# A change to a kernel

A Trainium2 kernel in raw Bass. Each change is traced through the code before it is run; then its result is given, and at the end why.

## The inputs

From the reference program:

~~~python
D_MODEL = 1024
BATCH = 1
SEQ = 1024
DEPTH = 1
DEC_BATCH = 1
DEC_SEQ = 1024
PAST_LEN = 128
MIX_WIDTH = D_MODEL
ATTN_WIDTH = MIX_WIDTH // 2
POOL_WIDTH = MIX_WIDTH - ATTN_WIDTH
HEAD_DIM = 64
N_HEADS = ATTN_WIDTH // HEAD_DIM
N_KV_HEADS = 2
GQA_GROUP = N_HEADS // N_KV_HEADS
KV_WIDTH = N_KV_HEADS * HEAD_DIM
ROT_PAIRS = HEAD_DIM // 4
ROPE_THETA = 10000.0
GRID_W = 64
Q_BLOCK = 128
POOL_WINDOWS = (2, 4, 8, 16)
N_POOL_GROUPS = len(POOL_WINDOWS)
POOL_GROUP_W = POOL_WIDTH // N_POOL_GROUPS
IN_WIDTH = ATTN_WIDTH + 2 * KV_WIDTH + POOL_WIDTH
N_EXPERTS = 16
CAPACITY_FACTOR = 2
D_FF = 2048
LN_EPS = 1e-5
RMS_EPS = 1e-6
ALPHA = (2.0 * DEPTH) ** 0.25
BETA = (8.0 * DEPTH) ** -0.25
kernel_name = "hybrid_attn_pool_ec_moe_encoder"
_drawn_inputs = setup_inputs
def setup_inputs(seed: int = 0) -> dict:
    key = jax.random.key(seed)
    ks = jax.random.split(key, 20)
    f32 = jnp.float32
    nrm = lambda k, shape, s: jax.random.normal(k, shape, f32) * s
    return {
        "x_prompt": jax.random.normal(ks[0], (BATCH, SEQ, D_MODEL), f32),
        "x_sample": jax.random.normal(ks[1], (DEC_BATCH, DEC_SEQ, D_MODEL), f32),
        "ln_in_g": 1.0 + nrm(ks[2], (D_MODEL,), 0.02),
        "ln_in_b": nrm(ks[3], (D_MODEL,), 0.02),
        "w_in": nrm(ks[4], (DEPTH, D_MODEL, IN_WIDTH), D_MODEL ** -0.5),
        "q_norm_g": 1.0 + nrm(ks[5], (DEPTH, HEAD_DIM), 0.02),
        "k_norm_g": 1.0 + nrm(ks[6], (DEPTH, HEAD_DIM), 0.02),
        "w_pool": nrm(ks[7], (DEPTH, N_POOL_GROUPS, POOL_GROUP_W, POOL_GROUP_W), POOL_GROUP_W ** -0.5),
        "pool_scale": 1.0 + nrm(ks[8], (DEPTH, POOL_WIDTH), 0.02),
        "w_out": nrm(ks[9], (DEPTH, MIX_WIDTH, D_MODEL), BETA * MIX_WIDTH ** -0.5),
        "ln1_g": 1.0 + nrm(ks[10], (DEPTH, D_MODEL), 0.02),
        "ln1_b": nrm(ks[11], (DEPTH, D_MODEL), 0.02),
        "w_router": nrm(ks[12], (DEPTH, D_MODEL, N_EXPERTS), D_MODEL ** -0.5),
        "w_gate": nrm(ks[13], (DEPTH, N_EXPERTS, D_MODEL, D_FF), D_MODEL ** -0.5),
        "w_up": nrm(ks[14], (DEPTH, N_EXPERTS, D_MODEL, D_FF), D_MODEL ** -0.5),
        "w_down": nrm(ks[15], (DEPTH, N_EXPERTS, D_FF, D_MODEL), BETA * D_FF ** -0.5),
        "ln2_g": 1.0 + nrm(ks[16], (DEPTH, D_MODEL), 0.02),
        "ln2_b": nrm(ks[17], (DEPTH, D_MODEL), 0.02),
    }
def setup_inputs(seed=0):
    import zlib
    import numpy as np
    out = dict(_drawn_inputs(seed))
    spreads = {}
    factors = {'ln_in_b': 2.867,
     'q_norm_g': 8.0,
     'k_norm_g': 8.0,
     'pool_scale': 7.677,
     'ln1_g': 2.688,
     'ln1_b': 2.755,
     'ln2_g': 2.855,
     'ln2_b': 2.874}
    for name, (base, spread) in spreads.items():
        noise = np.random.default_rng([zlib.crc32(name.encode()), seed]).standard_normal(out[name].shape)
        drawn = base * np.exp(spread * noise) if base else spread * noise
        out[name] = __import__('jax').numpy.asarray(drawn.astype(out[name].dtype))
    for name, factor in factors.items():
        out[name] = (out[name] * factor).astype(out[name].dtype)
    return out
~~~

## The kernel

This version passes the check below. Parts that the changes do not touch are left out, as marked.

~~~python
import numpy as np
from contextlib import ExitStack
import concourse.bass as bass
from concourse import mybir
def encoder_layer(nc, x, ln_in_g, ln_in_b, w_in, qk_gain, w_pool, pool_scale, w_out, ln1_g, ln1_b, w_router,
                  w_gate, w_up, w_down, ln2_g, ln2_b, rope_cos, rope_sin, pool_edge, eye, out):
    f32, f32r, u32 = mybir.dt.float32, mybir.dt.float32r, mybir.dt.uint32
    ALU, ACT, AX = mybir.AluOpType, mybir.ActivationFunctionType, mybir.AxisListType
    P = 128
    TOK, D = x.shape
    GROUPS = 2
    SEQ = TOK // GROUPS
    KD = D // P
    HD = 64
    HEADS, KVH = 8, 2
# ... lines 16 to 20 left out
    PAD = max(WINDOWS) // 2
    NW = len(WINDOWS)
    E, _, F = w_gate.shape
    KF = F // P
    CAP = 2 * SEQ // E
    LN_EPS, RMS_EPS, ALPHA = 1e-5, 1e-6, 2.0 ** 0.25
    TILES = TOK // P
    GT = SEQ // P
    def dram(name, shape, dt=f32):
        return nc.dram_tensor(name, shape, dt, kind="Internal").ap()
# ... lines 31 to 37 stand in the diff
    ctx = ExitStack()
    with ctx:
        def sem(name):
            return ctx.enter_context(nc.semaphore(name))
        def alloc(stack):
# ... lines 43 to 52 stand in the diff
            body(0, True, False)
            with eng.Fori(1, n - 1) as i:
                body(i, False, False)
            body(n - 1, False, True)
        sb = alloc(ctx)
# ... lines 58 to 67 left out
        sb, pb = alloc(sa), palloc(sa)
        PAIRS = TILES // 2
# ... lines 70 to 83 left out
        qkv = sb("qkv", [P, 2, KVH, KVC])
# ... lines 85 to 93 left out
        sb = alloc(keep)
        SLOTS = KVH * GROUPS
        QH = HEADS // KVH
        QC = QH * HD
        PAIR_H = QH // 2
        mix_at = sb("mix_at", [P, KVH, PAIR_H, TOK])
        mix_pl = sb("mix_pl", [P, NW, TOK])
        sB = ExitStack()
        sb, pb = alloc(sB), palloc(sB)
# ... lines 103 to 113 stand in the diff
        prob = sb("prob", [P, 2, SEQ])
        pt_h = sb("pt_h", [P, 2, GT, QB], f32r)
        pt_l = sb("pt_l", [P, 2, GT, QB], f32r)
        o_hl = sb("o_hl", [P, 2, QB])
        at_tok = sb("at_tok", [P, GT, 2 * HD])
        nmax = sb("nmax", [P, 2])
        rsum = sb("rsum", [P, 2 * GT])
        rinv = sb("rinv", [P, 2 * GT])
        ident_r = sb("ident_r", [P, P], f32r)
# ... lines 123 to 129 left out
        ps_s = [pb(f"ps_s{i}", [P, SEQ]) for i in range(2)]
        ps_t = [pb(f"ps_t{i}", [P, 4, P]) for i in range(2)]
        ps_pv = pb("ps_pv", [P, 512])
        ps_m = pb("ps_m", [P, 4, P])
        sB.close()
        sc = ExitStack()
        sb, pb = alloc(sc), palloc(sc)
# ... lines 137 to 163 left out
        sb, pb = alloc(se), palloc(se)
# ... lines 165 to 180 left out
        GOFF = 32
# ... lines 182 to 205 left out
        scat = [sem(f"scat{g}") for g in range(GROUPS)]
        sf = ExitStack()
        sb = alloc(sf)
        FR = 4
# ... lines 210 to 222 left out
        def used(e, c):
            if c < NUP:
                return gu_done, KF * e + 2 * (c // 2) + 2
# ... lines 226 to 233 stand in the diff
        m_full, m_free = sem("m_full"), sem("m_free")
        u_in, m_ready, pm_done, pl_ready = sem("u_in"), sem("m_ready"), sem("pm_done"), sem("pl_ready")
        pool_self = sem("pool_self")
# ... lines 237 to 263 stand in the diff
        win_hi, win_lo = sem("win_hi"), sem("win_lo")
        var_ready, sd_ready, xln_ready = sem("var_ready"), sem("sd_ready"), sem("xln_ready")
        xln_st = [sem(f"xln_st{i}") for i in range(2)]
        xt_done, xt_hi, xt_lo = sem("xt_done"), sem("xt_hi"), sem("xt_lo")
        q_done, kv_done, u_done = sem("q_done"), sem("kv_done"), sem("u_done")
        ss_ready, rms_sd = sem("ss_ready"), sem("rms_sd")
# ... lines 270 to 276 stand in the diff
        block = ctx.enter_context(nc.Block())
        @block.sync
        def _(sp):
            sp.dma_start(xin[:, 0, :], x[0:P, :]).then_inc(x_in[0], 16)
            sp.dma_start(xin[:, 1, :], x[P:2 * P, :]).then_inc(x_in[1], 16)
            for dst, src in ((ident[:, :], eye), (gain_b[:, 0, :], ln_in_g), (gain_b[:, 1, :], ln_in_b),
# ... lines 283 to 285 left out
                sp.dma_start(dst, src).then_inc(const_in, 16)
            for k in range(KD):
                if k >= RAW:
# ... lines 289 to 295 stand in the diff
                    rows = [bass.ds(at(sp, j * (2 * P) + k * P), P) for k in range(4)] if not (last_b and hf == 1) else \
                        [bass.ds(j * (2 * P) + k * P, P) for k in range(2)]
                    for tt in range(2):
                        sp.wait_ge(xln_ready, 2 * j + tt + 1)
                        sp.dma_start(xln_d[rows[tt], :], xln[:, tt, :]).then_inc(xln_st[tt], 16)
                        if not (last_b and hf == 1):
                            sp.dma_start(xin[:, tt, :], x[rows[2 + tt], :]).then_inc(x_in[tt], 16)
                    for tt in range(2):
                        sp.wait_ge(v_ready, 2 * j + tt + 1)
# ... lines 305 to 317 stand in the diff
                             (edge_t[:, :, :, :], pool_edge.rearrange("p (w s n) -> p w s n", w=NW, s=2)),
# ... lines 319 to 333 stand in the diff
                sp.dma_start(dst, src).then_inc(c_const, 16)
            for k in range(KM):
# ... lines 336 to 340 left out
            def stage_c(b, first, last_b):
                rows = [bass.ds(at(sp, (2 * b + k) * P), P) for k in range(2 if last_b else 4)]
                for sl in range(2):
                    i = 2 * b + sl
                    if not last_b:
                        sp.wait_ge(r_ready, 2 * i + 2)
                        sp.dma_start(res[:, sl, :], xln_d[rows[2 + sl], :]).then_inc(res_in[sl], 16)
                    sp.wait_ge(h_ready, i + 1)
                    sp.dma_start(h_d[rows[sl], :], hid[:, sl, :]).then_inc(h_st[sl], 16)
                    sp.wait_ge(acc_ready, i + 1)
                    sp.dma_start(acc_d[rows[sl], :], acc[:, sl, :]).then_inc(acc_st[sl], 16)
# ... lines 352 to 388 left out
        def _(pe):
            def stage_a(b, first, last_b):
                for hf in range(2):
# ... lines 392 to 404 left out
                    for tt in range(2):
# ... lines 406 to 408 left out
                        for ps, c0, c1, done in ((ps_q, 0, AW, q_done), (ps_kv, AW, QKVW, kv_done)):
# ... lines 410 to 412 left out
                            for k in range(KD):
# ... lines 414 to 417 left out
                                for n, (a, w) in enumerate(((xt_h, win_h), (xt_h, win_l), (xt_l, win_h))):
                                    last = nc.tensor.matmul(ps[:, 0:c1 - c0], a[:, hf, k, t], w[:, k, c0:c1],
                                                            start=k == 0 and n == 0, stop=k == KD - 1 and n == 2)
                            last.then_inc(done, 1)
                    for cp in range(2):
                        if not start:
                            pe.wait_ge(u_ready, 2 * j - 1 + cp)
                        for c in range(2):
                            c0 = QKVW + (2 * cp + c) * P
                            for k in range(KD):
                                for n, (w, a) in enumerate(((win_h, xt_h), (win_h, xt_l), (win_l, xt_h))):
                                    last = nc.tensor.matmul(ps_u[cp][:, c, :], w[:, k, c0:c0 + P], a[:, hf, k, :],
                                                            start=k == 0 and n == 0, stop=k == KD - 1 and n == 2)
                        last.then_inc(u_done, 1)
            steps(pe, PAIRS // 2, stage_a)
# ... lines 433 to 468 stand in the diff
                        if not (first and t == 0):
                            pe.wait_ge(pt_lo, 2 * (NSTEP * s + t) + r - 1)
                        for c in range(4):
                            k = 4 * r + c
                            last = nc.tensor.transpose(ps_t[r][:, c, :], prob[:, t % 2, k * P:(k + 1) * P], ident[:, :])
                        last.then_inc(t_done, 1)
# ... lines 475 to 481 stand in the diff
                        for n, pt in enumerate((pt_h, pt_l)):
                            last = nc.tensor.matmul(ps_pv[:, 0:QB], v_hl[:, k, :], pt[:, b % 2, k, :],
                                                    start=k == 0 and n == 0, stop=k == GT - 1 and n == 1)
                    last.then_inc(pv_done, 1)
                def add_halves(b):
                    pe.wait_ge(o_ready, NQB * s + b + 1)
                    m_turn(("add", b))
                    for c in range(2):
                        last = nc.tensor.matmul(ps_m[:, c, 0:HD], o_hl[:, b % 2, c * P:(c + 1) * P], ident2[:, :],
                                                start=True, stop=True)
                    last.then_inc(m_full, 1)
                def back(b):
                    m_turn(("back", b))
                    for c in range(2):
# ... lines 496 to 520 stand in the diff
                if n >= 2:
                    pe.wait_ge(pl_ready, n - 1)
                for c in range(SEQ // 512):
                    last = nc.tensor.matmul(ps_s[n % 2][:, c * 512:(c + 1) * 512], wp_sb[:, w, :],
                                            mix_pl[:, w, g * SEQ + c * 512:g * SEQ + (c + 1) * 512], start=True, stop=True)
                last.then_inc(pm_done, 1)
            stage_end(pe, 2)
            pe.wait_ge(c_const, 48)
            def out_proj(i, sl, c, start, first_tile):
# ... lines 530 to 533 left out
                for k in range(KM):
                    if first_tile and c == 0:
                        pe.wait_ge(wo_lo, k + 1)
                    cols = slice(c * 512, (c + 1) * 512)
                    for n, (a, w) in enumerate(((mx_h, wo_h), (mx_h, wo_l), (mx_l, wo_h))):
                        last = nc.tensor.matmul(ps_o[sl][:, cols], a[:, sl, k, :], w[:, k, cols],
                                                start=k == 0 and n == 0, stop=k == KM - 1 and n == 2)
                last.then_inc(o_done, 1)
# ... lines 542 to 635 left out
        def _(act):
            act.wait_ge(eps_set, 1)
            def ln_in_sd(j):
                for tt in range(2):
                    act.wait_ge(var_ready, 2 * j + tt + 1)
                    nc.scalar.activation(sd[:, tt, :], mv[:, tt, 1:2], ACT.Sqrt, bias=eps[:, 0:1]).then_inc(sd_ready, 1)
            def stage_a(b, first, last_b):
                for hf in range(2):
                    j = 2 * b + hf
                    start = first and hf == 0
                    for tt in range(2):
# ... lines 647 to 650 left out
                        nc.scalar.activation(xt_h[:, hf, :, tt * P:(tt + 1) * P], ps_xt[tt][:, :, :], ACT.Copy).then_inc(xt_hi, 1)
                    for tt in range(2):
# ... lines 653 to 655 left out
                            act.wait_ge(ss_ready, i)
                        nc.scalar.activation(sq[:, 0:AW], ps_q[:, :], ACT.Square)
# ... lines 658 to 664 stand in the diff
                        nc.scalar.activation(rn[:, tt, 0:HEADS + KVH], ss[:, tt, 0:HEADS + KVH], ACT.Sqrt,
                                             bias=eps[:, 1:2], scale=1.0 / HD).then_inc(rms_sd, 1)
                    if not (last_b and hf == 1):
                        ln_in_sd(j + 1)
                    row = at(act, j * (2 * P))
                    for cp in range(2):
# ... lines 671 to 673 left out
                        nc.scalar.activation(ust[:, hf, 2 * cp:2 * cp + 2, :], ps_u[cp][:, :, :], ACT.Copy).then_inc(u_ready, 1)
                    act.wait_ge(u_ready, 2 * j + 2)
                    act.dma_start(ut_d[:, :, bass.ds(row, 2 * P)].rearrange("w p t -> p w t"),
                                  ust[:, hf, :, :]).then_inc(u_st[hf], 16)
            ln_in_sd(0)
            for k in range(KD):
                act.wait_ge(win_in[k % RAW], 16 * (k // RAW + 1))
                nc.scalar.activation(win_h[:, k, :], win_raw[:, k % RAW, :], ACT.Copy).then_inc(win_hi, 1)
# ... lines 682 to 712 stand in the diff
                        act.wait_ge(t_done, 2 * (NSTEP * s + t) + r + 1)
                        if t % 2 == 0 and r == 0 and not (first and b < 2):
# ... lines 715 to 750 stand in the diff
                act.wait_ge(b_const, 80)
                nc.scalar.activation(mix_pl[:, w, g * SEQ:(g + 1) * SEQ], ps_s[n % 2][:, :], ACT.Identity,
                                     scale=psc[:, w:w + 1]).then_inc(pl_ready, 1)
            stage_end(act, 2)
            def mix_hi(i, sl, start):
                if not start:
                    act.wait_ge(o_done, 2 * i - 2)
                cols = bass.ds(at(act, i * P), P)
                nc.scalar.activation(mx_h[:, sl, 0:NW, :], mix_at.rearrange("p v j t -> p (v j) t")[:, :, cols], ACT.Copy)
                nc.scalar.activation(mx_h[:, sl, NW:KM, :], mix_pl[:, :, cols], ACT.Copy).then_inc(mx_hi, 1)
            mix_hi(0, 0, True)
            for k in range(KM):
                act.wait_ge(wo_in[k % 2], 16 * (k // 2 + 1))
                nc.scalar.activation(wo_h[:, k, :], wo_raw[:, k % 2, :], ACT.Copy).then_inc(wo_hi, 1)
            def logit_copy(i):
                act.wait_ge(l_done, i + 1)
                nc.scalar.activation(logits[:, bass.ds(i, 1), :], ps_l[:, 0:E].unsqueeze(1), ACT.Copy).then_inc(l_ready, 1)
            def ht_copy(i, start):
# ... lines 769 to 771 left out
                nc.scalar.activation(ht[:, :, :], ps_ht[:, :, :], ACT.Copy).then_inc(ht_ready, 1)
# ... lines 773 to 835 left out
        def _(dve):
# ... lines 837 to 863 left out
            def stage_a(b, first, last_b):
                for hf in range(2):
                    j = 2 * b + hf
                    start = first and hf == 0
                    for tt in range(2):
                        i = 2 * j + tt
                        dve.wait_ge(xt_hi, i + 1)
                        nc.vector.tensor_tensor(xt_l[:, hf, :, tt * P:(tt + 1) * P], ps_xt[tt][:, :, :],
                                                xt_h[:, hf, :, tt * P:(tt + 1) * P].bitcast(f32), ALU.subtract).then_inc(xt_lo, 1)
                    for tt in range(2):
# ... lines 874 to 876 left out
                        nc.vector.reduce_sum(ss[:, tt, 0:H], sq[:, :].rearrange("p (h c) -> p h c", c=HD), axis=AX.X).then_inc(ss_ready, 1)
# ... lines 878 to 885 left out
                        nc.vector.tensor_tensor(qn[:, tt, AW:QKW].rearrange("p (h c) -> p h c", c=HD),
                                                ps_kv[:, 0:KVW].rearrange("p (h c) -> p h c", c=HD),
                                                rn[:, tt, HEADS:H].unsqueeze(2).to_broadcast([P, KVH, HD]),
# ... lines 889 to 893 left out
            ln_in_apply(0, True)
            for k in range(KD):
# ... lines 896 to 913 stand in the diff
                        dve.wait_ge(pt_hi, 2 * (NSTEP * s + t) + r + 1)
# ... lines 915 to 938 stand in the diff
                dve.wait_ge(mx_hi, i + 1)
                nc.vector.tensor_tensor(mx_l[:, sl, 0:NW, :], mix_at.rearrange("p v j t -> p (v j) t")[:, :, cols],
                                        mx_h[:, sl, 0:NW, :].bitcast(f32), ALU.subtract)
                nc.vector.tensor_tensor(mx_l[:, sl, NW:KM, :], mix_pl[:, :, cols],
                                        mx_h[:, sl, NW:KM, :].bitcast(f32), ALU.subtract).then_inc(mx_lo, 1)
            mix_lo(0, 0)
            for k in range(KM):
                dve.wait_ge(wo_hi, k + 1)
                nc.vector.tensor_tensor(wo_l[:, k, :], wo_raw[:, k % 2, :], wo_h[:, k, :].bitcast(f32),
                                        ALU.subtract).then_inc(wo_lo, 1)
# ... lines 949 to 1065 left out
        def _(pool):
            pool.wait_ge(const_in, 96)
            def stage_a(b, first, last_b):
                for hf in range(2):
                    j = 2 * b + hf
                    start = first and hf == 0
                    for tt in range(2):
# ... lines 1073 to 1080 left out
                        for s in range(2):
                            sn = sin_t[:, bass.ds(i, 1), :].rearrange("p t (a s c) -> p t a s c", s=2, c=16)[:, :, :, s, :]
# ... lines 1083 to 1085 left out
                        cs = cos_t[:, bass.ds(i, 1), :]
                        nc.gpsimd.tensor_tensor(qn3, qn3, cs.to_broadcast([P, H, HD]), ALU.mult)
# ... lines 1088 to 1094 stand in the diff
                                                           rot[:, c0:c1].rearrange("p (v c) -> p v c", v=KVH), ALU.add)
                        last.then_inc(roped, 1)
            steps(pool, PAIRS // 2, stage_a)
            stage_end(pool, 1)
            nc.gpsimd.memset(upad[:, 0:PAD], 0.0)
            nc.gpsimd.memset(upad[:, PAD + SEQ:], 0.0)
            def split_q(n):
                s, h = divmod(n, QH)
# ... lines 1103 to 1109 stand in the diff
                nc.gpsimd.tensor_tensor(q_hl[:, n % 2, :, HD:P], q, q_hl[:, n % 2, :, 0:HD].bitcast(f32),
                                        ALU.subtract).then_inc(q_split, 1)
            def pool_window(n):
                g, w = divmod(n, NW)
                if n:
                    pool.wait_ge(m_ready, n)
                pool.dma_start(upad[:, PAD:PAD + SEQ], ut_d[w, :, g * SEQ:(g + 1) * SEQ]).then_inc(u_in, 16)
                pool.wait_ge(u_in, 16 * n + 16)
                src, n_in, width = upad, SEQ + 2 * PAD, 1
                for k in range(w + 1):
# ... lines 1120 to 1123 left out
                    src, width = dst, 2 * width
# ... lines 1125 to 1191 left out
    rows = lambda v: np.ascontiguousarray(np.broadcast_to(v, (128, v.shape[-1])))
# ... lines 1193 to 1195 left out
    col = np.tile(np.arange(grid_w), seq // grid_w).astype(np.float32)[:, None] * inv.astype(np.float32)
# ... lines 1197 to 1229 left out
~~~

## The check

Each version is built for the chip and then run in the instruction-level simulator with its race detector on. The run must end, and the outputs must be finite and agree with the reference within bounds. A version can fail by a data race, a semaphore race, a deadlock, NaN or inf, wrong values, a read of memory that it has not written, or a refusal by the build. The simulator fills memory that was never written with NaN and refuses most reads of bytes that still belong to an earlier tile.

## Change 1, to the kernel above

~~~diff
--- before.py
+++ after.py
@@ -31,7 +31,8 @@
     xln_d = dram("xln_d", (TOK, D))
     KVC = AW // KVH + 2 * HD
     q_d = dram("q_d", (KVH * TOK, AW // KVH))
-    kv_d = dram("kv_d", (KVH * TOK, 2 * HD))
+    k_d = dram("k_d", (KVH * TOK, HD))
+    v_d = dram("v_d", (KVH * TOK, HD))
     ut_d = dram("ut_d", (NW, P, TOK))
     h_d = dram("h_d", (TOK, D))
     acc_d = dram("acc_d", (TOK, D))
@@ -43,10 +44,6 @@
             return lambda name, shape, dt=f32: stack.enter_context(nc.sbuf_tensor(name, shape, dt))
         def palloc(stack):
             return lambda name, shape, dt=f32: stack.enter_context(nc.psum_tensor(name, shape, dt))
-        def some_steps(eng, n, body):
-            body(0, True)
-            with eng.Fori(1, n) as i:
-                body(i, False)
         def at(eng, value):
             return value if isinstance(value, int) else eng.snap(value)
         def steps(eng, n, body):
@@ -103,11 +100,12 @@
         QB = 2 * P
         NQB = QH * SEQ // QB
         q_raw = sb("q_raw", [P, GT, QC])
-        kv_raw = sb("kv_raw", [P, GT, 2 * HD])
+        k_raw = sb("k_raw", [P, GT, HD])
+        v_raw = sb("v_raw", [P, GT, HD])
         kd_h = sb("kd_h", [P, GT, P], f32r)
         kd_l = sb("kd_l", [P, GT, P], f32r)
-        kt_h = sb("kt_h", [P, SEQ], f32r)
-        kt_l = sb("kt_l", [P, SEQ], f32r)
+        kt_h = sb("kt_h", [P, 2 * SEQ], f32r)
+        kt_l = sb("kt_l", [P, 2 * SEQ], f32r)
         v_hl = sb("v_hl", [P, GT, P], f32r)
         q_hl = sb("q_hl", [P, 2, GT, P], f32r)
         qt_hl = sb("qt_hl", [P, 2, SEQ], f32r)
@@ -226,8 +224,8 @@
             return dn_done, (KF // 2) * e + (c - NUP) + 1
         stage_over = sem("stage_over")
         ident_ready = sem("ident_ready")
-        b_const, q_in, kv_in = sem("b_const"), sem("q_in"), sem("kv_in")
-        k_hi, kv_split = sem("k_hi"), sem("kv_split")
+        b_const, q_in, k_in, v_in = sem("b_const"), sem("q_in"), sem("k_in"), sem("v_in")
+        k_hi, k_split, v_hi, v_split = sem("k_hi"), sem("k_split"), sem("v_hi"), sem("v_split")
         q_split = sem("q_split")
         s_done, max_ready, exp_ready, t_done = sem("s_done"), sem("max_ready"), sem("exp_ready"), sem("t_done")
         pt_hi, pt_lo, pv_done, o_ready = sem("pt_hi"), sem("pt_lo"), sem("pv_done"), sem("o_ready")
@@ -237,27 +235,41 @@
         def stage_end(eng, n):
             eng.drain().then_inc(stage_over, 1)
             eng.wait_ge(stage_over, 5 * n)
-        turns = [("K", 0, r) for r in range(GT // 4)] + [("K", 1, r) for r in range(GT // 4)]
-        turns += [("Q", 0, r) for r in range(GT // 4)]
         NSTEP = QH * GT
+        k_turn_at = {6: (0, 0), 8: (0, 1), 22: (1, 0), 24: (1, 1)}
         q_turn_at = {3: 0, 5: 1}
-        def after_step(t):
-            pv = t // 2 - 1 if t % 2 == 0 and 2 <= t <= NSTEP else None
-            add = (t - 3) // 2 if t % 2 == 1 and 3 <= t <= NSTEP + 1 else None
-            back = (t - 4) // 2 if t % 2 == 0 and 4 <= t <= NSTEP + 2 else None
+        def before_step(t, last):
+            found = []
+            if t in k_turn_at and not last:
+                found.append(("K", *k_turn_at[t]))
+            if t < NSTEP and t % GT in q_turn_at and not (last and t // GT + 1 == QH):
+                found.append(("Q", (t // GT + 1) % QH, q_turn_at[t % GT]))
+            return found
+        def after_step(t, start):
+            pv = t // 2 - 1 if t % 2 == 0 else None
+            add = (t - 3) // 2 if t % 2 == 1 else None
+            back = (t - 4) // 2 if t % 2 == 0 and t >= 2 else None
             if back is not None and (back // (NQB // QH)) % 2 == 0:
                 back = None
-            return pv, add, back
-        for t in range(NSTEP + 3):
-            pv, add, back = after_step(t)
-            if t < NSTEP and t % GT in q_turn_at and t // GT + 1 < QH:
-                turns.append(("Q", t // GT + 1, q_turn_at[t % GT]))
-            if add is not None:
-                turns.append(("add", add))
-            if back is not None:
-                turns.append(("back", back))
-        turn = {what: n for n, what in enumerate(turns)}
-        TURNS = len(turns)
+            return tuple(None if b is not None and b < 0 and start else b for b in (pv, add, back))
+        def turns_of(last):
+            found = []
+            for t in range(NSTEP + (3 if last else 0)):
+                found += before_step(t, last)
+                _, add, back = after_step(t, False)
+                found += [("add", add)] if add is not None else []
+                found += [("back", back)] if back is not None else []
+            return {what: n for n, what in enumerate(found)}
+        turn_mid, turn_last = turns_of(False), turns_of(True)
+        TURNS = len(turn_mid)
+        first_turns = [("K", 0, 0), ("K", 0, 1), ("K", 1, 0), ("K", 1, 1), ("Q", 0, 0), ("Q", 0, 1)]
+        TURN0 = len(first_turns) - 2
+        def turn_no(s, last, what):
+            return TURNS * s + TURN0 + (turn_last if last else turn_mid)[what]
+        def q_turn(s, first, last, h):
+            if h == 0:
+                return len(first_turns) - 1 if first else turn_no(s - 1, False, ("Q", 0, 1))
+            return turn_no(s, last, ("Q", h, 1))
         const_in = sem("const_in")
         x_in = [sem(f"x_in{i}") for i in range(2)]
         win_in = [sem(f"win_in{i}") for i in range(RAW)]
@@ -270,7 +282,8 @@
         qn_ready, v_ready, roped = sem("qn_ready"), sem("v_ready"), sem("roped")
         u_ready = sem("u_ready")
         q_st = [sem(f"q_st{i}") for i in range(2)]
-        kv_st = [sem(f"kv_st{i}") for i in range(2)]
+        k_st = [sem(f"k_st{i}") for i in range(2)]
+        v_st = [sem(f"v_st{i}") for i in range(2)]
         u_st = [sem(f"u_st{i}") for i in range(2)]
         eps_set = sem("eps_set")
         stage_a_read = sem("stage_a_read")
@@ -289,7 +302,8 @@
                     sp.wait_ge(win_lo, k - RAW + 1)
                 sp.dma_start(win_raw[:, k % RAW, :], w_in[k * P:(k + 1) * P, :]).then_inc(win_in[k % RAW], 16)
             q_t = q_d.rearrange("(v t) c -> v t c", v=KVH)
-            kv_t = kv_d.rearrange("(v t) c -> v t c", v=KVH)
+            k_t = k_d.rearrange("(v t) c -> v t c", v=KVH)
+            v_t = v_d.rearrange("(v t) c -> v t c", v=KVH)
             def stage_a(b, first, last_b):
                 for hf in range(2):
                     j = 2 * b + hf
@@ -305,13 +319,16 @@
                         sp.wait_ge(roped, 2 * j + tt + 1)
                         sp.dma_start(q_t[:, rows[tt], :].rearrange("v p c -> p v c"),
                                      qkv[:, tt, :, 0:KVC - 2 * HD]).then_inc(q_st[tt], 16)
-                        sp.dma_start(kv_t[:, rows[tt], :].rearrange("v p c -> p v c"),
-                                     qkv[:, tt, :, KVC - 2 * HD:KVC]).then_inc(kv_st[tt], 16)
+                        sp.dma_start(k_t[:, rows[tt], :].rearrange("v p c -> p v c"),
+                                     qkv[:, tt, :, KVC - 2 * HD:KVC - HD]).then_inc(k_st[tt], 16)
+                        sp.dma_start(v_t[:, rows[tt], :].rearrange("v p c -> p v c"),
+                                     qkv[:, tt, :, KVC - HD:KVC]).then_inc(v_st[tt], 16)
             steps(sp, PAIRS // 2, stage_a)
             for tt in range(2):
                 sp.wait_ge(xln_st[tt], 16 * PAIRS)
                 sp.wait_ge(q_st[tt], 16 * PAIRS)
-                sp.wait_ge(kv_st[tt], 16 * PAIRS)
+                sp.wait_ge(k_st[tt], 16 * PAIRS)
+                sp.wait_ge(v_st[tt], 16 * PAIRS)
                 sp.wait_ge(u_st[tt], 8 * PAIRS)
             stage_end(sp, 1)
             for dst, src in ((ident2[0:HD, :], eye[0:HD, 0:HD]), (ident2[HD:P, :], eye[0:HD, 0:HD]),
@@ -319,15 +336,30 @@
                              (wp_sb[:, :, :], w_pool.rearrange("w c d -> c w d")),
                              (psc[:, :], pool_scale)):
                 sp.dma_start(dst, src).then_inc(b_const, 16)
-            def stage_b(s, first):
+            def load_k(s, first):
                 rows = bass.ds(at(sp, s * SEQ), SEQ)
                 if not first:
-                    sp.wait_ge(kv_split, 4 * s)
-                sp.dma_start(kv_raw[:, :, :], kv_d[rows, :].rearrange("(t p) c -> p t c", p=P)).then_inc(kv_in, 16)
+                    sp.wait_ge(k_split, 2 * s)
+                sp.dma_start(k_raw[:, :, :], k_d[rows, :].rearrange("(t p) c -> p t c", p=P)).then_inc(k_in, 16)
+            def load_v(s, first):
+                rows = bass.ds(at(sp, s * SEQ), SEQ)
+                if not first:
+                    sp.wait_ge(v_split, s)
+                sp.dma_start(v_raw[:, :, :], v_d[rows, :].rearrange("(t p) c -> p t c", p=P)).then_inc(v_in, 16)
+            def load_q(s, first):
+                rows = bass.ds(at(sp, s * SEQ), SEQ)
                 if not first:
                     sp.wait_ge(q_split, QH * s)
                 sp.dma_start(q_raw[:, :, :], q_d[rows, :].rearrange("(t p) c -> p t c", p=P)).then_inc(q_in, 16)
-            some_steps(sp, SLOTS, stage_b)
+            load_k(0, True)
+            load_q(0, True)
+            load_v(0, True)
+            def stage_b(s, first, last_s):
+                if not last_s:
+                    load_k(s + 1, False)
+                    load_v(s + 1, False)
+                    load_q(s + 1, False)
+            steps(sp, SLOTS, stage_b)
             stage_end(sp, 2)
             for dst, src in ((wr_sb[:, :, :], w_router.rearrange("(k p) e -> p k e", p=P)),
                              (gain_b[:, 0, :], ln1_g), (gain_b[:, 1, :], ln1_b)):
@@ -433,36 +465,42 @@
             stage_end(pe, 1)
             pe.wait_ge(b_const, 80)
             pe.wait_ge(ident_ready, 1)
-            def stage_b(s, first):
+            def through_m(number, what, s):
+                if what[0] == "K":
+                    _, lo, r = what
+                    src = (kd_h, kd_l)[lo]
+                    pe.wait_ge(k_split, 2 * s + 2)
+                else:
+                    _, h, r = what
+                    src = q_hl[:, h % 2, :, :]
+                    pe.wait_ge(q_split, QH * s + h + 1)
+                if not isinstance(number, int) or number > 0:
+                    pe.wait_ge(m_free, number)
+                for c in range(4):
+                    last = nc.tensor.transpose(ps_m[:, c, :].bitcast(f32r), src[:, 4 * r + c, :], ident_r[:, :])
+                last.then_inc(m_full, 1)
+            def scores(s, t, kt_at, early, q_number):
+                h = t // GT
+                if t % GT == 0:
+                    pe.wait_ge(m_free, q_number + 1)
+                if not early:
+                    pe.wait_ge(exp_ready, NSTEP * s + t - 1)
+                q = qt_hl[:, h % 2, (t % GT) * P:(t % GT + 1) * P]
+                for c in range(SEQ // 512):
+                    k = bass.ds(kt_at + c * 512, 512)
+                    cols = slice(c * 512, (c + 1) * 512)
+                    nc.tensor.matmul(ps_s[t % 2][:, cols], q, kt_h[:, k], start=True, stop=False)
+                    last = nc.tensor.matmul(ps_s[t % 2][:, cols], q, kt_l[:, k], start=False, stop=True)
+                last.then_inc(s_done, 1)
+            for n, what in enumerate(first_turns):
+                through_m(n, what, 0)
+            scores(0, 0, 0, True, q_turn(0, True, False, 0))
+            scores(0, 1, 0, True, None)
+            def stage_b(s, first, last_s):
+                here = at(pe, (s % 2) * SEQ)
+                there = at(pe, SEQ - (s % 2) * SEQ)
                 def m_turn(what):
-                    n = turn[what]
-                    if not (first and n == 0):
-                        pe.wait_ge(m_free, TURNS * s + n)
-                pe.wait_ge(kv_split, 4 * s + 2)
-                for lo, kd in enumerate((kd_h, kd_l)):
-                    for r in range(GT // 4):
-                        m_turn(("K", lo, r))
-                        for c in range(4):
-                            last = nc.tensor.transpose(ps_m[:, c, :].bitcast(f32r), kd[:, 4 * r + c, :], ident_r[:, :])
-                        last.then_inc(m_full, 1)
-                def q_transposes(h, r):
-                    pe.wait_ge(q_split, QH * s + h + 1)
-                    m_turn(("Q", h, r))
-                    for c in range(4):
-                        last = nc.tensor.transpose(ps_m[:, c, :].bitcast(f32r), q_hl[:, h % 2, 4 * r + c, :], ident_r[:, :])
-                    last.then_inc(m_full, 1)
-                def scores(t):
-                    h = t // GT
-                    if t % GT == 0:
-                        pe.wait_ge(m_free, TURNS * s + turn[("Q", h, 1)] + 1)
-                    if not (first and t < 2):
-                        pe.wait_ge(exp_ready, NSTEP * s + t - 1)
-                    q = qt_hl[:, h % 2, (t % GT) * P:(t % GT + 1) * P]
-                    for c in range(SEQ // 512):
-                        cols = slice(c * 512, (c + 1) * 512)
-                        nc.tensor.matmul(ps_s[t % 2][:, cols], q, kt_h[:, cols], start=True, stop=False)
-                        last = nc.tensor.matmul(ps_s[t % 2][:, cols], q, kt_l[:, cols], start=False, stop=True)
-                    last.then_inc(s_done, 1)
+                    pe.wait_ge(m_free, turn_no(s, last_s, what))
                 def transposes(t):
                     pe.wait_ge(exp_ready, NSTEP * s + t + 1)
                     for r in range(2):
@@ -475,7 +513,7 @@
                 def values(b):
                     pe.wait_ge(pt_lo, 2 * (NSTEP * s + 2 * b + 2))
                     if b == 0:
-                        pe.wait_ge(kv_split, 4 * s + 4)
+                        pe.wait_ge(v_split, s + 1)
                     if not (first and b == 0):
                         pe.wait_ge(o_ready, NQB * s + b)
                     for k in range(GT):
@@ -496,25 +534,24 @@
                         i = (2 * b + c) % GT
                         last = nc.tensor.transpose(ps_m[:, c, :], at_tok[:, i, :], ident[:, :])
                     last.then_inc(m_full, 1)
-                for r in range(2):
-                    q_transposes(0, r)
-                scores(0)
-                scores(1)
-                for t in range(NSTEP + 3):
+                for t in range(NSTEP + (3 if last_s else 0)):
                     if t < NSTEP:
                         if t + 2 < NSTEP:
-                            scores(t + 2)
+                            scores(s, t + 2, here, False, q_turn(s, first, last_s, (t + 2) // GT))
+                        elif not last_s:
+                            scores(s + 1, t + 2 - NSTEP, there, False, q_turn(s + 1, False, None, 0))
+                        for what in before_step(t, last_s):
+                            ahead = what[0] == "K" or what[1] == 0
+                            through_m(turn_no(s, last_s, what), what, s + 1 if ahead else s)
                         transposes(t)
-                        if t % GT in q_turn_at and t // GT + 1 < QH:
-                            q_transposes(t // GT + 1, q_turn_at[t % GT])
-                    pv, add, bk = after_step(t)
+                    pv, add, bk = after_step(t, first)
                     if pv is not None:
                         values(pv)
                     if add is not None:
                         add_halves(add)
                     if bk is not None:
                         back(bk)
-            some_steps(pe, SLOTS, stage_b)
+            steps(pe, SLOTS, stage_b)
             for n in range(GROUPS * NW):
                 g, w = divmod(n, NW)
                 pe.wait_ge(m_ready, n + 1)
@@ -658,7 +695,7 @@
                         act.wait_ge(kv_done, i + 1)
                         nc.scalar.activation(sq[:, AW:QKW], ps_kv[:, 0:KVW], ACT.Square)
                         if not start:
-                            act.wait_ge(kv_st[tt], 16 * j)
+                            act.wait_ge(v_st[tt], 16 * j)
                         nc.scalar.activation(qkv[:, tt, :, KVC - HD:KVC],
                                              ps_kv[:, KVW:2 * KVW].rearrange("p (v c) -> p v c", c=HD), ACT.Copy).then_inc(v_ready, 1)
                         act.wait_ge(ss_ready, i + 1)
@@ -682,31 +719,40 @@
             steps(act, PAIRS // 2, stage_a)
             stage_end(act, 1)
             nc.scalar.activation(ident_r[:, :], ident[:, :], ACT.Copy).then_inc(ident_ready, 1)
-            def stage_b(s, first):
-                act.wait_ge(kv_in, 16 * s + 16)
+            def k_hi_copy(s):
+                act.wait_ge(k_in, 16 * s + 16)
+                for d in range(2):
+                    last = nc.scalar.activation(kd_h[:, :, d * HD:(d + 1) * HD], k_raw[:, :, :], ACT.Copy)
+                last.then_inc(k_hi, 1)
+            def v_hi_copy(s, first):
+                act.wait_ge(v_in, 16 * s + 16)
                 if not first:
                     act.wait_ge(pv_done, NQB * s)
-                for d in range(2):
-                    last = nc.scalar.activation(kd_h[:, :, d * HD:(d + 1) * HD], kv_raw[:, :, 0:HD], ACT.Copy)
-                last.then_inc(k_hi, 1)
-                nc.scalar.activation(v_hl[:, :, 0:HD], kv_raw[:, :, HD:2 * HD], ACT.Copy).then_inc(k_hi, 1)
-                def full(what):
-                    act.wait_ge(m_full, TURNS * s + turn[what] + 1)
-                for lo, kt in enumerate((kt_h, kt_l)):
-                    for r in range(2):
-                        full(("K", lo, r))
-                        nc.scalar.activation(kt[:, r * 512:(r + 1) * 512], ps_m[:, :, :].bitcast(f32), ACT.Copy).then_inc(m_free, 1)
-                def q_copy(h, r):
-                    full(("Q", h, r))
-                    nc.scalar.activation(qt_hl[:, h % 2, r * 512:(r + 1) * 512], ps_m[:, :, :].bitcast(f32), ACT.Copy,
-                                         scale=HD ** -0.5).then_inc(m_free, 1)
-                def exp(t):
-                    act.wait_ge(max_ready, NSTEP * s + t + 1)
-                    if not (first and t < 2):
-                        act.wait_ge(t_done, 2 * (NSTEP * s + t - 1))
-                    i = t % (2 * GT)
-                    nc.scalar.activation(prob[:, t % 2, :], ps_s[t % 2][:, :], ACT.Exp, bias=nmax[:, t % 2:t % 2 + 1],
-                                         accum_out=rsum[:, i:i + 1]).then_inc(exp_ready, 1)
+                nc.scalar.activation(v_hl[:, :, 0:HD], v_raw[:, :, :], ACT.Copy).then_inc(v_hi, 1)
+            def from_m(number, what, kt_at):
+                act.wait_ge(m_full, number + 1)
+                src = ps_m[:, :, :].rearrange("p c t -> p (c t)")
+                if what[0] == "K":
+                    _, lo, r = what
+                    nc.scalar.activation((kt_h, kt_l)[lo][:, bass.ds(kt_at + r * 512, 512)], src, ACT.Copy).then_inc(m_free, 1)
+                else:
+                    _, h, r = what
+                    last = nc.scalar.activation(qt_hl[:, h % 2, r * 512:(r + 1) * 512], src, ACT.Copy, scale=HD ** -0.5)
+                    last.then_inc(m_free, 1)
+            def exp(s, t, early):
+                act.wait_ge(max_ready, NSTEP * s + t + 1)
+                if not early:
+                    act.wait_ge(t_done, 2 * (NSTEP * s + t - 1))
+                i = t % (2 * GT)
+                nc.scalar.activation(prob[:, t % 2, :], ps_s[t % 2][:, :], ACT.Exp, bias=nmax[:, t % 2:t % 2 + 1],
+                                     accum_out=rsum[:, i:i + 1]).then_inc(exp_ready, 1)
+            k_hi_copy(0)
+            for n, what in enumerate(first_turns):
+                from_m(n, what, 0)
+            v_hi_copy(0, True)
+            exp(0, 0, True)
+            exp(0, 1, True)
+            def stage_b(s, first, last_s):
                 def hi(t):
                     b = t // 2
                     for r in range(2):
@@ -715,36 +761,34 @@
                             act.wait_ge(pv_done, NQB * s + b - 1)
                         nc.scalar.activation(pt_h[:, b % 2, 4 * r:4 * r + 4, (t % 2) * P:(t % 2 + 1) * P],
                                              ps_t[r][:, :, :], ACT.Copy).then_inc(pt_hi, 1)
-                for r in range(2):
-                    q_copy(0, r)
-                exp(0)
-                exp(1)
-                if not first:
-                    col = at(act, s * SEQ + (s // 2) * SEQ * (PAIR_H - 1) * GROUPS)
-                else:
-                    col = 0
+                there = at(act, SEQ - (s % 2) * SEQ)
+                col = at(act, s * SEQ + (s // 2) * (2 * SEQ))
+                col_before = 0 if first else at(act, s * SEQ - SEQ + ((s - 1) // 2) * (2 * SEQ))
                 mix = mix_at.rearrange("p v j t -> p (v j t)")
-                for t in range(NSTEP + 3):
+                for t in range(NSTEP + (3 if last_s else 0)):
                     if t < NSTEP:
+                        for what in before_step(t, last_s):
+                            from_m(turn_no(s, last_s, what), what, there)
                         hi(t)
                         if t + 2 < NSTEP:
-                            exp(t + 2)
-                        if t % GT in q_turn_at and t // GT + 1 < QH:
-                            q_copy(t // GT + 1, q_turn_at[t % GT])
-                    pv, add, bk = after_step(t)
+                            exp(s, t + 2, False)
+                        elif not last_s:
+                            exp(s + 1, t + 2 - NSTEP, False)
+                        if t == 3 and not last_s:
+                            k_hi_copy(s + 1)
+                    pv, add, bk = after_step(t, first)
                     if pv is not None:
                         act.wait_ge(pv_done, NQB * s + pv + 1)
-                        if not (first and pv < 2):
-                            act.wait_ge(m_full, TURNS * s + (turn[("add", pv - 2)] if pv >= 2 else
-                                                             turn[("add", NQB - 2 + pv)] - TURNS) + 1)
                         nc.scalar.activation(o_hl[:, pv % 2, :], ps_pv[:, 0:QB], ACT.Copy).then_inc(o_ready, 1)
+                        if pv == -1:
+                            v_hi_copy(s, False)
                     if bk is not None:
-                        full(("back", bk))
-                        pair, qb = divmod(bk, 2 * GT // 2)
+                        act.wait_ge(m_full, turn_no(s, last_s, ("back", bk)) + 1)
+                        pair, qb = divmod(bk % NQB, GT)
                         off = pair * TOK + (qb % (GT // 2)) * QB
-                        nc.scalar.activation(mix[:, bass.ds(col + off, QB)],
+                        nc.scalar.activation(mix[:, bass.ds((col if bk >= 0 else col_before) + off, QB)],
                                              ps_m[:, 0:2, :].rearrange("p c t -> p (c t)"), ACT.Copy).then_inc(m_free, 1)
-            some_steps(act, SLOTS, stage_b)
+            steps(act, SLOTS, stage_b)
             for n in range(GROUPS * NW):
                 g, w = divmod(n, NW)
                 act.wait_ge(pm_done, n + 1)
@@ -896,18 +940,24 @@
                 split_w(k)
             steps(dve, PAIRS // 2, stage_a)
             stage_end(dve, 1)
-            def stage_b(s, first):
-                dve.wait_ge(k_hi, 2 * s + 1)
+            def k_lo_sub(s):
+                dve.wait_ge(k_hi, s + 1)
                 for d in range(2):
-                    nc.vector.tensor_tensor(kd_l[:, :, d * HD:(d + 1) * HD], kv_raw[:, :, 0:HD],
-                                            kd_h[:, :, d * HD:(d + 1) * HD].bitcast(f32), ALU.subtract).then_inc(kv_split, 1)
-                dve.wait_ge(k_hi, 2 * s + 2)
-                nc.vector.tensor_tensor(v_hl[:, :, HD:2 * HD], kv_raw[:, :, HD:2 * HD],
-                                        v_hl[:, :, 0:HD].bitcast(f32), ALU.subtract).then_inc(kv_split, 2)
-                def row_max(t):
-                    dve.wait_ge(s_done, NSTEP * s + t + 1)
-                    nc.vector.reduce_max(nmax[:, t % 2:t % 2 + 1], ps_s[t % 2][:, :], axis=AX.X,
-                                         negate=True).then_inc(max_ready, 1)
+                    nc.vector.tensor_tensor(kd_l[:, :, d * HD:(d + 1) * HD], k_raw[:, :, :],
+                                            kd_h[:, :, d * HD:(d + 1) * HD].bitcast(f32), ALU.subtract).then_inc(k_split, 1)
+            def v_lo_sub(s):
+                dve.wait_ge(v_hi, s + 1)
+                nc.vector.tensor_tensor(v_hl[:, :, HD:2 * HD], v_raw[:, :, :], v_hl[:, :, 0:HD].bitcast(f32),
+                                        ALU.subtract).then_inc(v_split, 1)
+            def row_max(s, t):
+                dve.wait_ge(s_done, NSTEP * s + t + 1)
+                nc.vector.reduce_max(nmax[:, t % 2:t % 2 + 1], ps_s[t % 2][:, :], axis=AX.X,
+                                     negate=True).then_inc(max_ready, 1)
+            k_lo_sub(0)
+            row_max(0, 0)
+            row_max(0, 1)
+            v_lo_sub(0)
+            def stage_b(s, first, last_s):
                 def lo(t):
                     b = t // 2
                     for r in range(2):
@@ -915,24 +965,28 @@
                         cols = slice((t % 2) * P, (t % 2 + 1) * P)
                         nc.vector.tensor_tensor(pt_l[:, b % 2, 4 * r:4 * r + 4, cols], ps_t[r][:, :, :],
                                                 pt_h[:, b % 2, 4 * r:4 * r + 4, cols].bitcast(f32), ALU.subtract).then_inc(pt_lo, 1)
-                row_max(0)
-                row_max(1)
-                for t in range(NSTEP + 3):
+                for t in range(NSTEP + (3 if last_s else 0)):
                     if t < NSTEP:
                         if t + 2 < NSTEP:
-                            row_max(t + 2)
+                            row_max(s, t + 2)
+                        elif not last_s:
+                            row_max(s + 1, t + 2 - NSTEP)
                         lo(t)
-                    _, add, _ = after_step(t)
+                        if t == 1 and not first:
+                            v_lo_sub(s)
+                        if t == 4 and not last_s:
+                            k_lo_sub(s + 1)
+                    _, add, _ = after_step(t, first)
                     if add is not None:
-                        h, i = add // (GT // 2), (2 * add) % GT
+                        h, i = (add % NQB) // (GT // 2), (2 * add) % GT
                         j = (2 * add) % (2 * GT)
                         nc.vector.reciprocal(rinv[:, j:j + 2], rsum[:, j:j + 2])
                         dve.drain()
-                        dve.wait_ge(m_full, TURNS * s + turn[("add", add)] + 1)
+                        dve.wait_ge(m_full, turn_no(s, last_s, ("add", add)) + 1)
                         nc.vector.tensor_tensor(at_tok[:, i:i + 2, (h % 2) * HD:(h % 2 + 1) * HD], ps_m[:, 0:2, 0:HD],
                                                 rinv[:, j:j + 2].unsqueeze(2).to_broadcast([P, 2, HD]),
                                                 ALU.mult).then_inc(m_free, 1)
-            some_steps(dve, SLOTS, stage_b)
+            steps(dve, SLOTS, stage_b)
             stage_end(dve, 2)
             def mix_lo(i, sl):
                 cols = bass.ds(at(dve, i * P), P)
@@ -1088,7 +1142,7 @@
                         pool.drain()
                         if not start:
                             pool.wait_ge(q_st[tt], 16 * j)
-                            pool.wait_ge(kv_st[tt], 16 * j)
+                            pool.wait_ge(k_st[tt], 16 * j)
                         for dst, c0, c1 in ((qkv[:, tt, :, 0:AW // KVH], 0, AW),
                                             (qkv[:, tt, :, AW // KVH:AW // KVH + HD], AW, QKW)):
                             last = nc.gpsimd.tensor_tensor(dst, qn[:, tt, c0:c1].rearrange("p (v c) -> p v c", v=KVH),
@@ -1103,7 +1157,7 @@
                 pool.wait_ge(q_in, 16 * s + 16)
                 if n >= 2:
                     s2, h2 = divmod(n - 2, QH)
-                    pool.wait_ge(m_full, TURNS * s2 + turn[("Q", h2, 1)] + 1)
+                    pool.wait_ge(m_full, q_turn(s2, s2 == 0, s2 == SLOTS - 1, h2) + 1)
                 q = q_raw[:, :, h * HD:(h + 1) * HD]
                 nc.gpsimd.tensor_copy(q_hl[:, n % 2, :, 0:HD], q)
                 pool.drain()
~~~

### Trace

Step 1. Inventory, in diff order.
- `kv_d` becomes `k_d` and `v_d`. `some_steps` is dropped.
- `kv_raw` becomes `k_raw` and `v_raw`. `kt_h` and `kt_l` grow to `2 * SEQ`.
- `kv_in`/`kv_split` become `k_in`, `v_in`, `k_split`, `v_hi`, `v_split`.
- Turn tables are rewritten: `before_step`, `after_step(t, start)`, `turns_of`, `TURN0`, `turn_no`, `q_turn`.
- `kv_st` becomes `k_st`/`v_st`. SP splits its stores and adds `load_k`, `load_v`, `load_q`.
- PE, ACT and DVE stage B: a prologue for slot 0, then slots overlap through `steps`, with three tail trips only in the last slot. ACT loses its `m_full` wait before the `o_hl` copy.
- Pool waits on `k_st` and on `q_turn`.

Step 2. Constants. GT=8, QH=4, NSTEP=32, QB=256, NQB=16, SLOTS=4, TOK=2048. `steps` runs slot 0 with first, slots 1 and 2 in the loop, and slot 3 with last.

Step 3. Stage A stores. K columns `KVC - 2 * HD:KVC - HD` are written by Pool, which waits for `k_st[tt]`. V columns are written by ACT, which waits for `v_st[tt]`. SP waits for `v_ready` and `roped` before storing, and waits for both new semaphores at 16 * PAIRS before `stage_end(sp, 1)`. `k_d` and `v_d` are therefore complete before `load_k(0, True)` and `load_v(0, True)`.

Step 4. Do the turn numbers agree? The middle list starts with t=1 add -1 (index 0), t=2 back -1 (1), and t=3 Q(1,0) (2). In slot 0 the two negative entries are skipped, and `first_turns` takes 0 to 5. Q(1,0) gets 0 + 4 + 2 = 6, which is next. The middle list holds 8 Q, 4 K, 16 adds (-1 to 14), and the backs -1, 4 to 7, 12, 13, which is 7, so TURNS=35. Slot 0 ends at 6 + 33 = 39, and slot 1 starts at 35 + 4 = 39. Slot 3 starts at 109, and slots 1 and 2 end at 39 + 70 = 109. The numbering is consistent on every engine, so the turns cause no hang.

Step 5. Do the seven backs cover the work? The old slot ran `back` at t=4 to 34, keeping blocks 4 to 7 and 12 to 15, which is eight; block 14 came at t=32 and block 15 at t=34. With the tail folded into the next slot, t=32 becomes t=0 and t=34 becomes t=2. At t=2 the new `(t - 4) // 2` is -1, and -1 // 4 = -1 is odd, so block 15 is kept. At t=0 it would be -2, and -2 // 4 = -1 is also odd, but the line reads `if t % 2 == 0 and t >= 2`, so the result is None. Block 14 of slots 0, 1 and 2 is never turned back. Only slot 3 reaches t=32 itself, giving 14.

Step 6. Could another instruction write those columns? For block 14, `divmod(bk % NQB, GT)` would give pair 1, qb 6, and off = 2048 + 2 * 256 = 2560. Slot 0 leaves `mix[:, 2560:2816]` unwritten; slot 1 (col 1024) leaves 3584:3840; slot 2 (col 4096) leaves 6656:6912. The other backs of pair 1 write offsets 2048 (12), 2304 (13) and 2816 (15). Pair 0 stays below 1024 relative to the column. Slot 3 (col 3072 + 2048 = 5120) writes its own ranges from 5120 and 7168. No printed stage B line fills the three holes. `add_halves(-2 + 16)` does run, so the block 14 result reaches `at_tok[:, 4:6, ...]`, and later adds overwrite it there.

Step 7. Who reads the holes? `mix_hi(i, sl, start)` copies `mix_at.rearrange("p v j t -> p (v j) t")[:, :, cols]` for every token tile. With v=0, j=1, the range 2560:2816 is tokens 512 to 767, tiles 4 and 5. `mix_lo` reads the same bytes, and they then feed `out_proj`. `mix_at` comes from `alloc(keep)` after stage A's tensors; the lines between are left out, so the bytes are either untouched or hold an older tensor's contents. Neither is a value of this buffer.

Step 8. Remaining places: K path. ACT makes `k_hi_copy(s + 1)` at t=3, DVE makes `k_lo_sub(s + 1)` at t=4, and PE transposes at t=6, 8, 22 and 24 after `k_split` 2(s+1)+2. The older readers of `kd_h` are finished because ACT waited on their `m_full`. `load_k(s + 1)` waits for `k_split` 2(s+1), and DVE's subtraction itself followed ACT's `k_hi`. The copies into the other `kt` half start after the previous slot's scores: `s_done` led through `max_ready` to exp. The next scores wait for `m_free` past Q(0,1), at t=29, which follows every K turn.

Step 9. V path. At t=0 of slot 1, PE issues `values(-1)`; ACT waits for `pv_done` 16, copies `o_hl`, waits again for 16 and overwrites `v_hl`. DVE finishes it at t=1, and PE's `values(0)` at t=2 waits for `v_split` 2. `load_v` of slot 2 waits for that same count. DVE's `lo(1)` needs only `hi(1)`, so no cycle forms.

Step 10. Is `o_hl` unprotected without its `m_full` wait? The ACT copy for pv waits for `pv_done` pv+1. PE issued `add_halves(pv - 2)` at t=2pv-1, before `values(pv)` at t=2pv+2. The Trainium skill's TensorE page states that MATMULs start and complete in program order, so that completion covers the old reader.

Step 11. Q path and small buffers. Q(0) for slot s+1 goes into `qt_hl[:, 0]` at t=27 and 29; head 2's last score was issued at t=21 and head 3 uses half 1. Pool's n=4(s+1) waits for head 2's second turn at t=21, well before t=27. `rsum` columns 14 and 15 are read at t=1 of the next slot, while the early exps write 0 to 3. Operand kinds are unchanged: ScalarE reads PSUM in f32 and writes SBUF. The `kt` growth is 8 KiB per partition, and the total cannot be formed from the printed lines.

Step 12. Weighing. The missing block 14 is certain on every schedule and stops nothing in stage B, so the run should end stage B and first go wrong when stage C reads `mix_at` columns that no instruction wrote. The likeliest report is a read of unwritten or leftover bytes. NaN in the output is the next reading, and finite wrong values a third if leftovers are let through. No earlier race or hang was found.

Verdict before the run: it reads memory that it has not written, or goes out of bounds (chance of passing: 4 in 100).

### Result

The version deadlocked.

~~~text
DeadlockException: Deadlock detected!
simulate(): machine quiescent with 7 timeline(s) still parked — deadlock:
  The program has branches, so an instruction said to be still to come may never run.
  Core 0: PE is stuck at I-5454 (EventSemaphore, just before kernel.py:521): pt_lo (Sem175) is 256 and must be >= 260. Everything found on this core that adds to it has run; DVE I-12920 (TensorTensor, kernel.py:966) is the last in program order.
  Core 0: PL is stuck at I-14363 (EventSemaphore, just before kernel.py:1203): stage_over (Sem159) is 8 and must be >= 10. ACT I-10831 (Drain, just before kernel.py:803) would add 1, but comes 18 instructions after I-10804, where ACT is stuck; 11 more instructions would add to it.
  Core 0: SP is stuck at I-326 (DMACopy, kernel.py:366): stage_over (Sem159) is 8 and must be >= 10. PL I-14394 (Drain, just before kernel.py:1208) would add 1, but comes 17 instructions after I-14363, where PL is stuck; 11 more instructions would add to it.
  Core 0: ACT is stuck at I-10804 (Activation, kernel.py:782): pv_done (Sem176) is 64 and must be >= 65. PE I-5470 (Matmult, kernel.py:521) would add 1, but comes 16 instructions after I-5454, where PE is stuck.
  Core 0: DVE is stuck at I-12931 (EventSemaphore, just before kernel.py:994): stage_over (Sem159) is 8 and must be >= 10. PL I-14394 (Drain, just before kernel.py:1208) would add 1, but comes 17 instructions after I-14363, where PL is stuck; 11 more instructions would add to it.
~~~

## Trying a fix

In the last slot, PE reaches t=34. `after_step` now gives `pv = t // 2 - 1` there, so `values(16)` runs for a slot with blocks 0 to 15. It wants `pt_lo` 2 * (32 * 3 + 2 * 16 + 2) = 260, while DVE adds two in each of 128 steps: 256. ACT waits for that block's `pv_done`, 16 * 3 + 16 + 1 = 65; the others wait on `stage_over`. The rewritten `pv` line set it off by dropping `t <= NSTEP`. The repair must restore that bound where all engines read it.

The same function holds the fault of Step 5: `t >= 2` drops block 14's `back`. Admitting -2 at t=0 puts three negative turns first, so `TURN0` must subtract three.

~~~diff
--- before.py
+++ after.py
@@ -247,7 +247,7 @@
             return found
         def after_step(t, start):
-            pv = t // 2 - 1 if t % 2 == 0 else None
+            pv = t // 2 - 1 if t % 2 == 0 and t <= NSTEP else None
             add = (t - 3) // 2 if t % 2 == 1 else None
-            back = (t - 4) // 2 if t % 2 == 0 and t >= 2 else None
+            back = (t - 4) // 2 if t % 2 == 0 else None
             if back is not None and (back // (NQB // QH)) % 2 == 0:
                 back = None
@@ -264,5 +264,5 @@
         TURNS = len(turn_mid)
         first_turns = [("K", 0, 0), ("K", 0, 1), ("K", 1, 0), ("K", 1, 1), ("Q", 0, 0), ("Q", 0, 1)]
-        TURN0 = len(first_turns) - 2
+        TURN0 = len(first_turns) - 3
         def turn_no(s, last, what):
             return TURNS * s + TURN0 + (turn_last if last else turn_mid)[what]
~~~

At t=34 only block 15's `back` remains, so `pt_lo` 256 and `pv_done` 64 suffice. Block 14 now turns back at t=0 of the next slot, after add 14 has freed `ps_m`, using `col_before`. TURNS becomes 36: slot 0 ends at 38, slot 1 starts at 39, and slot 3 starts at 111 after 110. The main risk is a value fault or race that the deadlock hid; the numbering and orders recount cleanly. Chance of passing: 86 in 100.

The patched version passed the check.

The run confirms that no wait of the patched version is left without its increments and that its values agree; it was not run on a chip. The bound on `pv` cures the hang and adds no order, and the change keeps its overlap across slots. No run tested the `back` and `TURN0` hunks alone, so the missing block 14 rests on the code, and so does the need for both hunks.

## Why change 1 failed

The rule comes from the code and the message: no remaining instruction can meet the wait, so no schedule can avoid the hang. Before the change, `2 <= t <= NSTEP` kept the tail trips from naming a block past the last. The Trainium skill's page on debugging hangs lists unsatisfiable semaphore waits as a usual cause, so a chip would hang too.

The trace in hindsight. Step 12 said the run "should end stage B"; that was assumed, and it is false. Step 1 named the "three tail trips only in the last slot", but no step evaluated `pv` on them. Step 9 traced `values(-1)` and `values(0)` and stopped; step 5 worked out t = 32 and 34 for `back` alone. Putting t = 34 into the failing version's `after_step` gives (16, None, 15), and the removed bound stood in the diff.

The turn counts of step 4 hold for the failing version, since `pv` enters no turn list; its conclusion about hangs reaches no further than the turns.

The hole of steps 5 to 7 follows from the code. The `back` turns go missing before the hang, but stage C would read the hole only after it, so the outcome of that read was not run. The patched version does not have it.

Step 11 misplaces a turn: Pool's n = 4(s+1) waits for Q(2,1), which falls at t = 13; t = 21 is Q(3,1). The ordering it argued survives.

To carry over. When a per-slot loop is folded into a pipeline across slots and the bounds of an index helper are removed, evaluate every returned index on the last slot's tail trips as well as the first, and compare each resulting wait with the total its producers can reach.
